# Retuned planner constants: GpSimd share of the multiply set to none, look-ahead horizon and cost weights, backlog and runway limits, and the frequency of extra VectorE passes

A Trainium2 kernel in Tile, reviewed for correctness before it was run.

## The reference

~~~python
import numpy as np
def setup_inputs():
    batch, n_q_heads, n_kv_heads, seq, head_dim = (8, 8, 2, 1024, 64)
    return {'q': np.random.randn(batch, n_q_heads, seq, head_dim).astype(np.float32) * 0.1, 'k': np.random.randn(batch, n_kv_heads, seq, head_dim).astype(np.float32) * 0.1, 'v': np.random.randn(batch, n_kv_heads, seq, head_dim).astype(np.float32) * 0.1}
def reference(q: np.ndarray, k: np.ndarray, v: np.ndarray) -> np.ndarray:
    n_q_heads = q.shape[1]
    n_kv_heads = k.shape[1]
    heads_per_group = n_q_heads // n_kv_heads
    head_dim = q.shape[-1]
    scale = 1.0 / np.sqrt(head_dim)
    output = np.zeros_like(q)
    for g in range(n_kv_heads):
        q_start = g * heads_per_group
        q_end = q_start + heads_per_group
        q_group = q[:, q_start:q_end, :, :].copy()
        k_group = k[:, g:g + 1, :, :].copy()
        v_group = v[:, g:g + 1, :, :].copy()
        scores = scale * np.matmul(q_group, k_group.transpose(0, 1, 3, 2))
        scores_max = np.max(scores, axis=-1, keepdims=True)
        attn = np.exp(scores - scores_max)
        attn = attn / (np.sum(attn, axis=-1, keepdims=True) + 1e-08)
        output[:, q_start:q_end, :, :] = np.matmul(attn, v_group)
    return output.astype(np.float32)
import numpy as _np_drawn
_drawn = setup_inputs
def setup_inputs():
    _np_drawn.random.seed(158817809)
    return _drawn()
~~~

## The kernel before

This version passed the check below.

~~~python
import math
from contextlib import ExitStack
import concourse.bass as bass
import concourse.tile as tile
from concourse import bass_utils, mybir
from concourse._compat import with_exitstack
from concourse.masks import make_identity
M_START = 5250
M_KREST = 650
M_SWAP = 1600
M_Q1 = 3400
M_QSTEP = 2700
M_WARM = 6400
M_FILL = 40000
M_IDLE = 350
M_DUMMY = 110
M_SEE = 51
M_PAIR = 226
M_PTAIL = 205
M_SWITCH = 93
M_MM = 31.2
M_PVTAIL = 180
M_ACT = 917
M_ATAIL = 107
M_FIX = 66
M_DTAIL = 80
M_DEP = 34
M_D1 = 1.042
M_D2 = 0.521
M_D4 = 0.261
M_REC = 90
M_GP = 850
M_GLATE = 1500
M_GAP = 120
M_RUNWAY = 1800
M_BACK = 2500
M_WAIT = 150
M_TOL = 100
HORIZON = 5500
W_A = .72
W_D = .28
W_P = .3
W_LAG = 0
INF = float("inf")
PB = 7
NPIECE = 8
GRAIN = 2
MXD = 2
MORE = 12
TAIL = 2
GC = 256
GQ = 2
STEPS = (("zh", M_D4), ("two", M_D4), ("mul", M_D2), ("add", M_D2))
class Chain:
    def __init__(self, id, nsteps):
        self.id, self.nsteps = id, nsteps
        self.pairs = []
        self.at = 0
        self.parts = 1
        self.cols = 1024
        self.end = 0
    def copy(self):
        c = Chain.__new__(Chain)
        c.__dict__.update(self.__dict__)
        c.pairs = self.pairs[:]
        return c
    def left(self):
        n = len(self.pairs)
        return sum(
            M_FIX + (self.cols if k == "mul" else 1024) * n * r
            for k, r in STEPS[self.at : self.nsteps]
        )
class State:
    LISTS = "nxt dcount pcnt pmax a_of mms slot aq dq out norms lastp".split()
    def copy(self):
        c = State.__new__(State)
        c.__dict__.update(self.__dict__)
        for k in self.LISTS:
            setattr(c, k, getattr(self, k)[:])
        new = {}
        def twin(ch):
            if ch is None:
                return None
            if ch.id not in new:
                new[ch.id] = ch.copy()
            return new[ch.id]
        c.chains = [twin(x) for x in self.chains]
        c.open = twin(self.open)
        c.gq = [(t, twin(x), i) for t, x, i in self.gq]
        c.heads = {k: v[:] for k, v in self.heads.items()}
        c.ev = None
        return c
    def note(self, *e):
        if self.ev is not None:
            self.ev.append(e)
class Plan:
    def __init__(self, nj, npt, nct, nyt):
        self.nj, self.npt, self.nct, self.nyt = nj, npt, nct, nyt
        self.last = (nj - 1) * NPIECE
        self.groups = [(i, min(i + PB, self.last)) for i in range(0, self.last, PB)]
        self.groups += [(self.last, self.last + NPIECE)]
        self.group_of = [g for g, (lo, hi) in enumerate(self.groups) for _ in range(lo, hi)]
        self.qready = [M_START] + [M_START + M_Q1 + M_QSTEP * j for j in range(nj - 1)]
        s = State()
        s.nxt = [0] * nj
        s.dcount = [0] * nj
        s.pcnt = [0] * nj
        s.pmax = [0] * nj
        s.a_of = [0] * nj
        s.mms = [8] * nj
        s.slot = [M_START, M_START + M_KREST, M_START + M_SWAP - 600]
        s.aq, s.dq = [], []
        s.out = [M_START, M_START]
        s.norms, s.gq = [], []
        s.tP = s.tA = M_START
        s.tD = M_START + M_SWAP
        s.tG = M_START + 9000
        s.endA, s.endD = s.tA, s.tD
        s.idleA = s.idleD = s.waste = 0
        s.mode = s.open = s.dlast = None
        s.dend = 0
        s.chains, s.heads, s.nch = [], {}, 0
        s.pc = s.done = s.a = s.used_p = s.used_c = 0
        s.lastp, s.left, s.spare = [INF] * 8, 8, None
        s.placed = 0
        s.end = False
        s.ev = []
        self.run(s)
    def ready(self, s, j, c, t):
        s.pcnt[j] += 1
        s.pmax[j] = max(s.pmax[j], t)
        if j == self.nj - 1:
            s.lastp[c] = t
    def part(self, s, ch, end):
        ch.parts -= 1
        ch.end = max(ch.end, end)
        if not ch.parts:
            for j, c in ch.pairs:
                self.ready(s, j, c, ch.end)
    def act(self, s):
        t = s.tA
        if not s.aq:
            s.tA = max(t, s.tP) + 1
        elif s.aq[0][0] > t:
            s.tA = s.aq[0][0]
        else:
            _, sl, j, c = s.aq.pop(0)
            s.note(t, "act", sl, j, c)
            s.idleA += t - s.endA
            s.tA = s.endA = t + M_ACT
            s.slot[sl] = s.tA + M_ATAIL + M_SEE
            self.ready(s, j, c, s.slot[sl])
    def gpsimd(self, s, t, j):
        g = s.placed + 1
        if 4 * g - 1 <= j < self.nj and 4 * g < self.nj:
            s.placed = g
            s.note(t, "gplace", None, g, None)
            s.tG = t + M_GP
        elif s.gq and s.gq[0][0] <= t and s.tG <= t:
            _, ch, i = s.gq.pop(0)
            s.note(t, "gmul", None, ch.id, i)
            s.tG = t + M_GP
            self.part(s, ch, s.tG + M_SEE + M_GLATE)
    def dve(self, s):
        t, nj, end = s.tD, self.nj, None
        if s.dq and s.dq[0][0] <= t:
            _, sl, j, c = s.dq.pop(0)
            n = len(STEPS) if j >= nj - TAIL else 3
            if s.open and s.open.nsteps != n:
                s.chains.append(s.open)
                s.open = None
            if s.open is None:
                s.open = Chain(s.nch, n)
                s.heads[s.nch] = []
                s.nch += 1
                s.used_c += 1
            ch = s.open
            ch.pairs.append((j, c))
            if j not in s.heads[ch.id]:
                s.heads[ch.id].append(j)
            self.gpsimd(s, t, j)
            s.note(t, "dpass", sl, (ch.id, len(ch.pairs) - 1), (j, c))
            end = t + M_FIX + 1024 * M_D1
            s.slot[sl] = end + M_DTAIL + M_SEE
            s.dlast = (ch.id, 0)
            if len(ch.pairs) == 2:
                s.chains.append(ch)
                s.open = None
        elif s.norms and s.norms[0][0] <= t and s.norms[0][1] == "rec":
            _, _, lo, hi = s.norms[0]
            s.note(t, "rec", (lo, hi), None, None)
            end = t + M_REC
            s.dlast = lo
            s.norms[0] = (end, "norm", lo, hi)
        else:
            best = None
            if s.norms and s.norms[0][0] <= t:
                late = s.dlast == s.norms[0][2]
                best = (late, 5 if late else 0, None)
            for ch in s.chains:
                late = s.dlast == (ch.id, ch.at) and ch.at in (0, 3)
                key = (late, 3 - ch.at, ch)
                if best is None or key[:2] < best[:2]:
                    best = key
            if best:
                at = max(t, s.dend + M_DEP) if best[0] else t
                ch = best[2]
                if ch is None:
                    _, _, lo, hi = s.norms.pop(0)
                    s.note(t, "norm", (lo, hi), None, None)
                    end = at + M_FIX + 64 * (hi - lo) * M_D1
                    s.out[self.group_of[lo] % 2] = end + M_DTAIL + M_SEE
                    s.dlast = None
                    s.end = s.pc == self.last and not s.left and not s.norms
                else:
                    n = len(ch.pairs)
                    kind, rate = STEPS[ch.at]
                    if kind == "zh" and GC and ch.pairs[0][0] < nj - TAIL - 3 and len(s.gq) < GQ:
                        end = at + M_FIX + 1024 * n * rate
                        s.gq += [(end + M_DTAIL + M_SEE, ch, i) for i in range(n)]
                        ch.parts += n
                        ch.cols -= GC
                    cols = ch.cols if kind == "mul" else 1024
                    s.note(t, kind, None, ch.id, n, cols)
                    end = at + M_FIX + cols * n * rate
                    ch.at += 1
                    s.dlast = (ch.id, ch.at)
                    if ch.at == ch.nsteps:
                        s.chains.remove(ch)
                        self.part(s, ch, end + M_DTAIL + M_SEE)
        if end:
            s.idleD += t - s.endD
            s.tD = s.endD = end
            s.dend = end + M_DTAIL
        else:
            s.tD = max(t, s.tP) + 1
            for q in (s.dq, s.norms):
                if q:
                    s.tD = min(s.tD, q[0][0])
    def pick_d(self, s):
        for j in range(s.a, min(self.nj, s.a + 3)):
            if s.nxt[j] < 8 and s.dcount[j] < MXD + (j % MORE == MORE // 2) and self.qready[j] <= s.tP:
                return j
        return None
    def choices(self, s):
        t, nj = s.tP, self.nj
        while s.a < nj and s.nxt[s.a] == 8:
            s.a += 1
        a = s.a
        cold = 2 if t < M_WARM else 1
        free = [x for x in (0, 1, 2) if s.slot[x] <= t]
        runway = s.tA - t + M_ACT * len(s.aq)
        slack = runway - cold * M_PAIR - M_PTAIL - (M_SWITCH if s.mode != "s" else 0)
        can_a = a < nj and len(s.aq) < 2 and self.qready[a] <= t and s.used_p < self.npt
        dj = None
        held = len({ch.id for ch in s.chains} | {x[1].id for x in s.gq})
        if not s.dq and held < self.nyt and (s.open or s.used_c < self.nct):
            if max(s.tD - t, 0) + sum(ch.left() for ch in s.chains) < M_BACK:
                dj = self.pick_d(s)
        s.free, s.dj = free, dj
        can = []
        kind = None
        if free:
            can += ["A"] * can_a + ["D"] * (dj is not None)
            if dj is not None:
                if not can_a:
                    kind = "D"
                elif len(free) > 1 or slack <= M_GAP or s.mode == "s":
                    other = min(s.slot[x] for x in (0, 1, 2) if x != free[0])
                    late = not s.aq and other > s.tA - M_PAIR - M_PTAIL + M_TOL
                    kind = "A" if late or slack <= M_PAIR else "D"
            elif can_a:
                full = len(free) > 1 or s.mode == "s"
                if slack <= M_GAP or (full and runway < M_RUNWAY):
                    kind = "A"
        pv = s.pc < self.last and (
            s.done > 0
            or (
                s.pcnt[s.pc // NPIECE] == 8
                and s.pmax[s.pc // NPIECE] <= t
                and s.out[self.group_of[s.pc] % 2] <= t
            )
        )
        wait = s.mode == "s" and any(t < x <= t + M_WAIT for x in s.slot)
        can += ["V"] * pv + ["W"] * (wait and (can_a or dj is not None))
        if kind is None:
            if wait and (dj is not None or (can_a and runway < M_RUNWAY + M_WAIT)):
                kind = "W"
            elif pv:
                kind = "V"
            elif s.left and a == nj and (free or s.spare is not None) and min(s.lastp) <= t:
                kind = "L"
            elif t < M_FILL and all(x <= t or x > t + M_IDLE for x in s.slot):
                kind = "F"
            else:
                kind = "W"
        return kind, [x for x in can if x != kind]
    def turn(self, s, mode):
        if s.mode != mode:
            s.tP += M_SWITCH
            s.waste += M_SWITCH
            s.mode = mode
    def pe(self, s, kind):
        t, nj = s.tP, self.nj
        if kind in "AD":
            self.turn(s, "s")
            sl = s.free[0]
            j = s.a if kind == "A" else s.dj
            c = s.nxt[j]
            s.nxt[j] += 1
            s.note(s.tP, "score", sl, j, c)
            s.tP += M_PAIR * (2 if t < M_WARM else 1)
            s.slot[sl] = INF
            (s.aq if kind == "A" else s.dq).append((s.tP + M_PTAIL, sl, j, c))
            if kind == "A":
                s.a_of[j] += 1
                s.used_p += 1
            else:
                s.dcount[j] += 1
                if j < nj - TAIL:
                    s.mms[j] += 1
        elif kind == "V":
            self.turn(s, "v")
            total = s.mms[s.pc // NPIECE]
            n = min(GRAIN, total - s.done)
            if total - s.done - n < 2:
                n = total - s.done
            s.note(s.tP, "pv", s.pc, s.done, n)
            s.tP += n * M_MM
            s.done += n
            if s.done == total:
                s.done = 0
                s.pc += 1
                lo, hi = self.groups[self.group_of[s.pc - 1]]
                if s.pc == hi:
                    s.out[self.group_of[lo] % 2] = INF
                    s.norms.append((s.tP + M_PVTAIL, "rec", lo, hi))
                if s.pc % NPIECE == 0:
                    j = s.pc // NPIECE - 1
                    s.used_p -= s.a_of[j]
                    for ch in list(s.heads):
                        if j in s.heads[ch]:
                            s.heads[ch].remove(j)
                        if not s.heads[ch] and not (s.open and s.open.id == ch):
                            del s.heads[ch]
                            s.used_c -= 1
        elif kind == "L":
            if s.spare is None:
                s.spare = s.free[0]
                s.slot[s.spare] = INF
            self.turn(s, "v")
            c = min(range(8), key=lambda c: s.lastp[c])
            s.lastp[c] = INF
            s.left -= 1
            s.note(s.tP, "pvl", c, s.left, None)
            s.tP += NPIECE * M_MM
            if not s.left:
                s.norms.append((s.tP + M_PVTAIL, "rec", self.last, self.last + NPIECE))
        elif kind == "F":
            s.note(s.tP, "dummy", None, None, None)
            s.tP += M_DUMMY
            s.mode = "v"
        else:
            x = min([x for x in s.slot if x > t] + [max(s.tA, t) + 1, max(s.tD, t) + 1, t + 60])
            s.tP = max(x, t + 5)
            s.waste += s.tP - t
        if s.open and not s.dq and s.a >= nj - 2 and self.pick_d(s) is None:
            s.chains.append(s.open)
            s.open = None
    def step(self, s):
        t = min(s.tP, s.tA, s.tD)
        if t > 1e6:
            raise RuntimeError("the plan does not end")
        if s.tA == t:
            self.act(s)
        elif s.tD == t:
            self.dve(s)
        else:
            return t
        return None
    def cost(self, s, kind, until):
        self.pe(s, kind)
        while min(s.tP, s.tA, s.tD) < until and not s.end:
            if self.step(s):
                self.pe(s, self.choices(s)[0])
        a = s.idleA + max(0, until - s.endA)
        d = s.idleD + max(0, until - s.endD)
        return W_A * a + W_D * d + W_P * s.waste - W_LAG * s.pc
    def run(self, s):
        while not s.end:
            t = self.step(s)
            if t is None:
                continue
            kind, others = self.choices(s)
            if others and HORIZON:
                best = self.cost(s.copy(), kind, t + HORIZON)
                for x in others:
                    c = self.cost(s.copy(), x, t + HORIZON)
                    if c < best - 1:
                        best, kind = c, x
            self.pe(s, kind)
        self.s, self.spare, self.ev = s, s.spare, s.ev
        self.end = max(s.tP, s.tA, s.tD)
        self.ev.sort(key=lambda e: e[0])
@with_exitstack
def kernel_body(
    ctx: ExitStack,
    tc: tile.TileContext,
    q: bass.AP,
    k: bass.AP,
    v: bass.AP,
    out: bass.AP,
):
    nc = tc.nc
    FP32 = mybir.dt.float32
    BF16 = mybir.dt.bfloat16
    U16 = mybir.dt.uint16
    AF = mybir.ActivationFunctionType
    ALU = mybir.AluOpType
    Sync = mybir.DependencyInfo(mybir.DependencyClass.Sync, mybir.DependencyReason.DATA)
    B, H, S, D = q.shape
    G = k.shape[1]
    HPG = H // G
    NC = S // 128
    NH = NC // 2
    HS = S // 2
    NJ = B * H
    scale = 1.0 / math.sqrt(D)
    EXP_A = scale * 128.0 / math.log(2.0)
    EXP_B = 127.0 * 128.0 - 128.0 * math.log2(1.5) - 0.1829
    NPT = 34
    NCT = 8
    NYT = 4
    plan = Plan(NJ, NPT - 2, NCT - 1, NYT - 1)
    dram = ctx.enter_context(tc.tile_pool(name="dram", bufs=1, space=bass.MemoryType.DRAM))
    kvp = ctx.enter_context(tc.tile_pool(name="kvp", bufs=1))
    ktp = ctx.enter_context(tc.tile_pool(name="ktp", bufs=4))
    qp = ctx.enter_context(tc.tile_pool(name="qp", bufs=10))
    vsp = ctx.enter_context(tc.tile_pool(name="vsp", bufs=2))
    pp = ctx.enter_context(tc.tile_pool(name="pp", bufs=NPT))
    yp = ctx.enter_context(tc.tile_pool(name="yp", bufs=NYT))
    ep = ctx.enter_context(tc.tile_pool(name="ep", bufs=NCT))
    zp = ctx.enter_context(tc.tile_pool(name="zp", bufs=NCT))
    rp = ctx.enter_context(tc.tile_pool(name="rp", bufs=4))
    banks = {
        x: ctx.enter_context(tc.tile_pool(name=x, bufs=1, space=bass.MemoryType.PSUM))
        for x in ("sp0", "sp1", "sp2", "op0", "op1")
    }
    ctx.enter_context(tc.manual_schedule())
    sps = [None] * 3
    ops = [None] * 2
    def new_slot(i):
        sps[i] = banks[f"sp{i}"].tile([128, 2, HS], FP32, name=f"sp{i}")
        return sps[i]
    def new_bank(i):
        ops[i] = banks[f"op{i}"].tile([128, 512], FP32, name=f"ops{i}")
        return ops[i]
    RING = PB * NPIECE
    ost = kvp.tile([128, RING, D], FP32, name="ost")
    va = kvp.tile([128, B * G, NH, 2, D + 1], BF16, name="va")
    warm = kvp.tile([128, HS], BF16, name="warm")
    ident = kvp.tile([128, 128], BF16, name="ident")
    nc.vector.memset(warm, 0.0)
    ones = nc.vector.memset(va[:, :, :, :, D : D + 1], 1.0)
    kt, qt, qd, kd, vs = {}, {}, {}, {}, {}
    def cast_q(j):
        b, h = divmod(j, H)
        t = dram.tile([HS, 2 * D], BF16, name=f"qd{j}")
        qd[j] = t
        if j == NJ - 1:
            return nc.gpsimd.dma_start(
                out=t.rearrange("(c p) d -> p c d", p=128), in_=rows(q[b, h], True)
            )
        return nc.gpsimd.dma_start(
            out=t.rearrange("(a x) d -> a (x d)", x=4),
            in_=q[b, h].rearrange("(a x) d -> a (x d)", x=8),
        )
    def cast_k(b, g):
        t = dram.tile([HS, 2 * D], BF16, name=f"kd{b}_{g}")
        kd[(b, g)] = t
        return nc.gpsimd.dma_start(
            out=t.rearrange("(a x) d -> a (x d)", x=4),
            in_=k[b, g].rearrange("(a x) d -> a (x d)", x=8),
        )
    def rows(x, fours=False):
        how = "(p c two) d -> p c (two d)" if fours else "(c p two) d -> p c (two d)"
        return x.rearrange(how, p=128, two=2)
    def load_v(b, g):
        t = vsp.tile([128, NH, 2 * D], FP32, name="vs")
        vs[(b, g)] = t
        return nc.sync.dma_start(out=t, in_=rows(v[b, g], b == g == 0))
    def place_v(b, g):
        return nc.gpsimd.tensor_copy(
            out=va[:, b * G + g, :, :, 0:D],
            in_=vs.pop((b, g)).rearrange("p c (two d) -> p c two d", two=2),
        )
    def turn_k(b, g):
        t = ktp.tile([128, 2, HS], BF16, name="kt")
        kt[(b, g)] = t
        nc.sync.dma_start_transpose(out=t[:, 0:1, :], in_=kd[(b, g)])
    def copy_k(b, g):
        t = kt[(b, g)]
        nc.sync.dma_start(out=t[D : 2 * D, 1, :], in_=t[0:D, 0, :])
        nc.sync.dma_start(out=t[0:D, 1, :], in_=t[D : 2 * D, 0, :])
    def turn_q(j):
        t = qp.tile([128, 1, HS], BF16, name="qt")
        qt[j] = t
        nc.sync.dma_start_transpose(out=t, in_=qd[j])
    need, pvs, done = {}, {}, {}
    places = {}
    for t, kind, x, j, *_ in plan.ev:
        if kind == "score":
            need.setdefault(j, t)
        if kind == "pv":
            pvs.setdefault(x // NPIECE, t)
        if kind == "gplace":
            places[j] = t
    f32 = {x: kvp.tile([128, NH, 2 * D], FP32, name=f"{x}32") for x in "kq"}
    b16 = {x: kvp.tile([128, NH, 2 * D], BF16, name=f"{x}16") for x in "kq"}
    kt[(0, 0)] = ktp.tile([128, 2, HS], BF16, name="kt")
    qt[0] = qp.tile([128, 1, HS], BF16, name="qt")
    k0, q0 = kt[(0, 0)], qt[0]
    def load(e, x, lo, hi):
        src = {"q": q, "k": k}[x][0, 0]
        return e.dma_start(out=f32[x][:, lo:hi], in_=rows(src, True)[:, lo:hi])
    load(nc.sync, "k", 0, 1)
    load(nc.scalar, "q", 0, NH)
    rest = load(nc.sync, "k", 1, NH)
    tc.add_manual_dep(rest.ins, ones.ins.name, Sync, reason="loads in time, not sooner")
    cast_q(1)
    make_identity(nc, ident)
    cast_q(2)
    new_bank(0)
    new_bank(1)
    def dummy(n, cols):
        for _ in range(n):
            nc.tensor.matmul(
                ops[1][:, 0:cols], lhsT=warm[:, 0:128], rhs=warm[:, 0:cols], start=True, stop=True
            )
    dummy(6, HS)
    dummy(1, 128)
    def place(e, x, lo, hi):
        to, src = b16[x][:, lo:hi], f32[x][:, lo:hi]
        if e is nc.vector:
            return e.tensor_copy(out=to, in_=src)
        return e.activation(out=to, in_=src, func=AF.Copy)
    place(nc.vector, "k", 0, 1)
    ins = place(nc.scalar, "q", 0, 2)
    place(nc.vector, "q", 2, NH)
    tc.add_manual_dep(load_v(0, 0).ins, ins.ins.name, Sync, reason="loads in time, not sooner")
    s0, s1, s2 = new_slot(0), new_slot(1), new_slot(2)
    def turn(x, lo, hi, to):
        for c in range(lo, hi):
            nc.tensor.matmul(
                to[:, c * 128 : (c + 1) * 128], lhsT=b16[x][:, c, :], rhs=ident,
                start=True, stop=True,
            )
    turn("q", 0, 2, s1[:, 0])
    turn("q", 2, NH, s0[:, 1])
    turn("k", 0, 1, s0[:, 0])
    h = HS // 2
    nc.scalar.activation(out=q0[:, 0, 0:h], in_=s1[:, 0, 0:h], func=AF.Copy)
    nc.vector.tensor_copy(out=q0[:, 0, h:HS], in_=s0[:, 1, h:HS])
    nc.vector.tensor_copy(out=k0[:, 0, 0:128], in_=s0[:, 0, 0:128])
    place(nc.scalar, "k", 1, NH)
    def rest_k0():
        turn("k", 1, NH, s2[:, 0])
        for lo, hi in ((128, 256), (256, HS)):
            nc.vector.tensor_copy(out=k0[:, 0, lo:hi], in_=s2[:, 0, lo:hi])
    def swap_k0():
        for c in range(NH):
            for half in range(2):
                lo = half * D
                nc.tensor.matmul(
                    ops[0][lo : lo + D, c * 128 : (c + 1) * 128],
                    lhsT=b16["k"][:, c, D - lo : 2 * D - lo], rhs=ident, start=True, stop=True,
                )
        nc.vector.tensor_copy(out=k0[:, 1, :], in_=ops[0])
    turn_q(1)
    ev = list(plan.ev)
    n = len(ev)
    for j in range(NJ):
        b, h = divmod(j, H)
        at = need[j]
        g = h // HPG
        if h % HPG == 0 and j:
            ev.append((at - 19000, "ck", None, (b, g), None))
            ev.append((at - 12500, "tk", None, (b, g), None))
            ev.append((at - 4000, "cp", None, (b, g), None))
            ev.append((places[j // HPG] - 8000, "lv", None, (b, g), None))
        if j == 0:
            ev.append((M_START + 100, "pl", None, (b, g), None))
        if j > 2:
            ev.append((at - 18000, "cq", None, j, None))
        if j > 1:
            ev.append((at - 11000, "tq", None, j, None))
    for x in [e for e in plan.ev if e[1] == "norm"]:
        lo, hi = x[2]
        for j in range(NJ - 1):
            if lo < (j + 1) * NPIECE <= hi:
                ev.append((x[0] + 700, "store", None, j, None))
        if lo >= plan.last:
            ev.append((x[0] + 1, "store", None, NJ - 1, None))
    order = {id(e): i for i, e in enumerate(ev)}
    ev.sort(key=lambda e: (e[0], order[id(e)]))
    pt, yt, et, zt, where = {}, {}, {}, {}, {}
    now = None
    where_s = {}
    exps, stores = [], []
    def flat(t):
        return t.bitcast(BF16).rearrange("p i a b -> p i (a b)")
    def terms(j, par):
        for ci in range(NC):
            c = ci if par == 0 else (ci + NH) % NC
            if (j, c) in where:
                ch, i = where[(j, c)]
                if j < NJ - TAIL:
                    yield ci, et[ch].bitcast(BF16)[:, i, par, :]
                yield ci, zt[ch].bitcast(BF16)[:, i, par, :]
            elif (j, c) in pt:
                yield ci, pt[(j, c)][:, par, :]
    begun = [e[0] for e in ev if e[1] in ("gmul", "gplace")]
    casts = []
    vec, gps = None, None
    def cast(kind, j):
        ins = cast_k(*j) if kind == "ck" else cast_q(j)
        if now:
            tc.add_manual_dep(ins.ins, now.ins.name, Sync, reason="loads in time, not sooner")
    for when, kind, x, j, c, *cols in ev:
        if casts and casts[0][0] < when - 3000:
            cast(*casts.pop(0)[1:])
        if kind in ("ck", "cq"):
            if gps is None or not GC:
                cast(kind, j)
            else:
                casts.append((when, kind, j))
        elif kind in ("gmul", "gplace"):
            if kind == "gplace":
                gps = place_v(*divmod(j, G))
            else:
                z = flat(zt[j])[:, c, 1024 - GC :]
                gps = nc.gpsimd.tensor_tensor(
                    out=z, in0=flat(yt[j])[:, c, 1024 - GC :], in1=z, op=ALU.mult
                )
            tc.add_manual_dep(gps.ins, vec.ins.name, Sync, reason="VectorE needs the port before")
            later = [t for t in begun if t > when]
            if casts and (not later or later[0] > when + 2300):
                cast(*casts.pop(0)[1:])
        elif kind == "tk":
            turn_k(*j)
        elif kind == "cp":
            copy_k(*j)
        elif kind == "tq":
            turn_q(j)
        elif kind == "lv":
            load_v(*j)
        elif kind == "pl":
            place_v(*j)
        elif kind == "score":
            b, h = divmod(j, H)
            t = kt[(b, h // HPG)]
            where_s[(j, c)] = new_slot(x)
            for half in range(2):
                lo = half * D
                ci = (c + NH * half) % NC
                now = nc.tensor.matmul(
                    sps[x][:, half, :],
                    lhsT=t[lo : lo + D, c // NH, ci % NH * 128 : (ci % NH + 1) * 128],
                    rhs=qt[j][lo : lo + D, 0, :],
                    start=True,
                    stop=True,
                )
            if len(where_s) == 1:
                rest_k0()
                swap_k0()
        elif kind == "act":
            p = pp.tile([128, 2, HS], BF16, name="pt")
            pt[(j, c)] = p
            exps.append(nc.scalar.activation(out=p, in_=where_s[(j, c)], func=AF.Exp, scale=scale))
            if len(exps) % (NPT - 6) == 0:
                tc.add_manual_dep(
                    exps[-1].ins, exps[-6].ins.name, Sync, reason="buffers written before"
                )
        elif kind == "dpass":
            ch, i = j
            where[c] = j
            if i == 0:
                yt[ch] = yp.tile([128, 2, 2, HS], U16, name="yt")
            vec = nc.vector.tensor_scalar(
                out=yt[ch][:, i, :, :], in0=where_s[c],
                scalar1=EXP_A, scalar2=EXP_B, op0=ALU.mult, op1=ALU.add,
            )
        elif kind == "zh":
            zt[j] = zp.tile([128, 2, 2, HS], U16, name="zt")
            vec = nc.vector.tensor_scalar(
                out=zt[j][:, 0:c], in0=yt[j][:, 0:c], scalar1=0x7F, scalar2=0x3F00,
                op0=ALU.bitwise_and, op1=ALU.bitwise_or,
            )
        elif kind == "two":
            et[j] = ep.tile([128, 2, 2, HS], U16, name="et")
            vec = ins = nc.vector.tensor_scalar(
                out=et[j][:, 0:c], in0=yt[j][:, 0:c], scalar1=0x7F80, scalar2=None,
                op0=ALU.bitwise_and,
            )
            while stores and stores[0][0] < when - 10000:
                tc.add_manual_dep(ins.ins, stores.pop(0)[1].ins.name, Sync, reason="old stores")
        elif kind == "mul":
            z = flat(zt[j])[:, 0:c, 0 : cols[0]]
            vec = nc.vector.tensor_tensor(
                out=z, in0=flat(yt[j])[:, 0:c, 0 : cols[0]], in1=z, op=ALU.mult
            )
        elif kind == "add":
            z = zt[j].bitcast(BF16)[:, 0:c]
            vec = nc.vector.tensor_tensor(
                out=z, in0=et[j].bitcast(BF16)[:, 0:c], in1=z, op=ALU.add
            )
        elif kind == "pv":
            job, piece = divmod(x, NPIECE)
            b, h = divmod(job, H)
            qs, par = divmod(piece, 2)
            lo = x % PB * (D + 1)
            every = list(terms(job, par))
            if x == plan.groups[plan.group_of[x]][0] and j == 0:
                new_bank(plan.group_of[x] % 2)
            for i in range(j, j + c):
                ci, p = every[i]
                nc.tensor.matmul(
                    ops[plan.group_of[x] % 2][:, lo : lo + D + 1],
                    lhsT=p[:, qs * 128 : (qs + 1) * 128],
                    rhs=va[:, b * G + h // HPG, ci % NH, ci // NH, :],
                    start=(i == 0),
                    stop=(i == len(every) - 1),
                )
        elif kind == "dummy":
            dummy(1, 128)
        elif kind == "pvl":
            b, h = divmod(NJ - 1, H)
            first = j == NC - 1
            if first:
                new_slot(plan.spare)
            for i in range(NPIECE):
                par = i % 2
                every = [
                    (ci, p) for ci, p in terms(NJ - 1, par) if ci == (x if par == 0 else (x + NH) % NC)
                ]
                lo = i % 4 * (D + 1)
                for n, (ci, p) in enumerate(every):
                    nc.tensor.matmul(
                        sps[plan.spare][:, i // 4, lo : lo + D + 1],
                        lhsT=p[:, i // 2 * 128 : (i // 2 + 1) * 128],
                        rhs=va[:, b * G + h // HPG, ci % NH, ci // NH, :],
                        start=(first and i % 4 == 0 and n == 0),
                        stop=(j == 0 and n == len(every) - 1),
                        skip_group_check=True,
                    )
        elif kind in ("rec", "norm"):
            lo, hi = x
            n = hi - lo
            r = lo % RING
            if lo < plan.last:
                o = ops[plan.group_of[lo] % 2][:, 0 : n * (D + 1)]
                o = o.rearrange("p (s d) -> p s d", d=D + 1)
                sums = o[:, :, D]
            else:
                o2 = sps[plan.spare][:, :, 0 : 4 * (D + 1)]
                o2 = o2.rearrange("p b (s d) -> p b s d", d=D + 1)
                sums = o2[:, :, :, D]
            if kind == "rec":
                rec = rp.tile([128, NPIECE], FP32, name="rec")
                to = rec[:, 0:n]
                if lo >= plan.last:
                    to = to.rearrange("p (b s) -> p b s", b=2)
                vec = nc.vector.reciprocal(out=to, in_=sums)
            else:
                to, by = ost[:, r : r + n, :], rec[:, 0:n].unsqueeze(2).to_broadcast([128, n, D])
                if lo < plan.last:
                    o = o[:, :, 0:D]
                else:
                    o = o2[:, :, :, 0:D]
                    to = to.rearrange("p (b s) d -> p b s d", b=2)
                    by = by.rearrange("p (b s) d -> p b s d", b=2)
                vec = nc.vector.tensor_tensor(out=to, in0=o, in1=by, op=ALU.mult)
        elif kind == "store":
            b, h = divmod(j, H)
            r = j * NPIECE % RING
            ins = nc.sync.dma_start(
                out=rows(out[b, h], j in (0, NJ - 1)),
                in_=ost[:, r : r + NPIECE, :].rearrange("p (s two) d -> p s (two d)", two=2),
            )
            stores.append((when, ins))
_INS = ['q', 'k', 'v']
_OUTS = [((8, 8, 1024, 64), 'float32')]
def kernel(**inputs):
    import numpy as _np
    import concourse.bacc as _bacc
    import concourse.tile as _tile
    from concourse import mybir as _mybir
    from concourse.bass_utils import run_bass_kernel_spmd as _run
    nc = _bacc.Bacc("TRN2", target_bir_lowering=False, num_devices=1)
    arrays, args = {}, []
    for name in _INS:
        a = _np.ascontiguousarray(inputs[name])
        if a.dtype.kind in "iu":
            a = a.astype(_np.int64)
        arrays[f"in_{name}_dram"] = a
        args.append(nc.dram_tensor(f"in_{name}_dram", a.shape, _mybir.dt.from_np(a.dtype), kind="ExternalInput").ap())
    for i, (shape, dtype) in enumerate(_OUTS):
        dt = _mybir.dt.from_np(_np.dtype(dtype))
        args.append(nc.dram_tensor(f"out_{i}_dram", shape, dt, kind="ExternalOutput").ap())
    with _tile.TileContext(nc) as tc:
        kernel_body(tc, *args)
    r = _run(nc, [arrays], core_ids=[0])
    got = tuple(r.results[0][f"out_{i}_dram"] for i in range(len(_OUTS)))
    return got[0]
~~~

## The change

The kernel plans the whole attention schedule in Python, then emits it in that order under manual scheduling. This version gives the polynomial multiply of the VectorE exponential entirely to VectorE (`GC = 0`), so, apart from `make_identity`, GpSimd only places V and issues the casting DMAs. The look-ahead is lengthened to 9000 ns, weighted toward ScalarE idle time, and no longer charges for TensorE switching. A third VectorE tile per head becomes rarer (`MORE = 32`), since VectorE now carries the full multiply.

~~~diff
--- before.py
+++ after.py
@@ -29,27 +29,27 @@
 M_D2 = 0.521
 M_D4 = 0.261
 M_REC = 90
 M_GP = 850
-M_GLATE = 1500
+M_GLATE = 2000
 M_GAP = 120
-M_RUNWAY = 1800
-M_BACK = 2500
+M_RUNWAY = 2200
+M_BACK = 3000
 M_WAIT = 150
-M_TOL = 100
-HORIZON = 5500
-W_A = .72
+M_TOL = 0
+HORIZON = 9000
+W_A = 1.0
 W_D = .28
-W_P = .3
+W_P = 0
 W_LAG = 0
 INF = float("inf")
 PB = 7
 NPIECE = 8
 GRAIN = 2
 MXD = 2
-MORE = 12
+MORE = 32
 TAIL = 2
-GC = 256
+GC = 0
 GQ = 2
 STEPS = (("zh", M_D4), ("two", M_D4), ("mul", M_D2), ("add", M_D2))
 class Chain:
     def __init__(self, id, nsteps):
~~~

## The check

The check is the build for the chip, then a run in the instruction-level simulator with its race detector on. The run must end, and the outputs must be finite and agree with the reference within bounds. The ways it can end:

A. it passes
B. a data race: two accesses to the same memory (SBUF, PSUM or DRAM) that nothing orders, a PSUM bank conflict among them
C. a semaphore race: a wait that different increments can meet, or an increment or clear that is not ordered with a wait and can change what the wait sees
D. deadlock or hang: instructions wait on each other for ever, whether the build finds the cycle, the simulator stops, or the run times out
E. NaN or inf turns up in an output or on the way
F. wrong values: finite, but they differ from the reference by more than the check allows
G. a read of memory that was never written or still holds another tile's data, or an access out of bounds
H. the build refuses the kernel: no space, an operand or instruction that the hardware rules do not allow, or a check of the builder such as low-precision accumulation
I. the chip stops the program with an error

## The review, before the run

The device instructions keep their form. What changes is the order in which `plan.ev` emits them, and that no `gmul` event exists. The risk is therefore any place where correctness rests on the plan's timing instead of on a tracked dependency.

**GC = 0 paths.** `if kind == "zh" and GC and ...` never queues work, so `ch.parts` stays 1 and `ch.cols` stays 1024. `mul` then covers `0:1024`, a form that late chains already used. `gpsimd()` still notes `gplace` on passes with `j >= 4*g - 1`, so `places` is filled and V is placed before the PV of job 4g. `vec` is set by then. `if gps is None or not GC: cast(kind, j)` casts at once, 7 µs of plan time before the matching `tq`. Safe.

**SBUF slots.** `used_p` is limited to 32 against 34 `pt` buffers, and `used_c` to 7 against 8 for `et`/`zt`. `held < nyt` allows 3 `yt` against 4. A count drops only after the releasing `pv` or `mul` has been noted, so every slot wait points to an earlier instruction. `qt` has 10 buffers for about five live jobs. No cycle found.

**Score banks.** `s.slot[sl] = INF` lasts until `act` or `dpass`, so `new_slot` always follows the previous reader. Tile orders the accesses.

**PV banks.** `new_bank` runs on the first matmul of a group, after `s.out[...] <= t`, which is finite only once that bank's norm is noted. Each piece begins with `start=(i == 0)`; pieces run one after another in disjoint 65-column ranges.

**Least trusted: the filler matmul.** `dummy(1, 128)` writes zeros into `ops[1][:, 0:cols]`. Planner choice `F` tests only `t < M_FILL` (40000) and the score slots, never whether `ops[1]` holds finished pieces. If `F` falls while an odd group's finished pieces await `rec`, the first piece's sum becomes 0, its reciprocal inf and the product NaN. Tile would see only an ordered overwrite on TensorE.

`F` needs `pv` false, which after PV starts means a job boundary with the next job unready, or a wait for a bank. At `pc = 8`, piece 7 is live in `ops[1]`; at `pc = 24`, pieces 21 to 23 are. At 16 and 32, the danger is only an odd group whose norm is not yet emitted.

The old GpSimd multiply could not start before `M_START + 9000` and added `M_GLATE`, so job 0 became ready near 19 µs and TensorE stayed well behind. Now job 0 is ready near 14.5 µs, so the margin shrinks.

Hand-stepping the default policy from 5250, with plausible look-ahead picks, gives:
- Job 0's PV ends near 19.1 to 19.8 µs; job 1 is ready at 17.2 to 18.0.
- Job 1's PV ends near 24.5 to 25.2; job 2 is ready at 23.3 to 23.9.
- Job 2's PV ends near 29.8 to 30.2; job 3 is ready at 29.7 to 30.3. This one is close to zero, of either sign.
- Job 3's PV ends near 35.3; job 4 is ready near 33.7.
- Job 4's PV ends past 40 µs, where `F` is off.

TensorE needs about 2496 (PV) + 1808 (scores) + 1116 (switches) = 5420 ns per job, against 6 × 917 = 5502 on ScalarE, so it gains little. `W_P = 0` lets the look-ahead accept extra switches, which slows TensorE further and widens the margin. `F` also requires no score slot to free within 350 ns. A hit is possible but not the likelier case.

**Output ring, stores.** 56 pieces is eight groups; a job's store is emitted long before its ring slots are rewritten, and Tile tracks the overlap.

**Plan termination.** Extra passes fall on jobs 16 and 48 only. Odd pairing between them is covered by `pick_d` reaching `a + 2`, and the tail flush closes an open chain. Planning work grows less than twofold.

**Numerics.** There are slightly fewer approximated tiles than before; the approximation itself is unchanged.

Chances: A 0.67, B 0.03, C 0.01, D 0.04, E 0.12, F 0.07, G 0.02, H 0.03, I 0.01.

Forecast: A.

## The result

The version produced NaN or inf.

~~~text
NonfiniteError: rec_804 has 8192 nonfinite elements, 14.285714285714285%
~~~

## The repair

A later version passed the same check. Against the failing version:

~~~diff
--- before.py
+++ after.py
@@ -290,11 +290,13 @@
                 kind = "V"
             elif s.left and a == nj and (free or s.spare is not None) and min(s.lastp) <= t:
                 kind = "L"
-            elif t < M_FILL and all(x <= t or x > t + M_IDLE for x in s.slot):
+            elif t < M_FILL and all(x <= t or x > t + M_IDLE for x in s.slot + [self.other(s, t)]):
                 kind = "F"
             else:
                 kind = "W"
         return kind, [x for x in can if x != kind]
+    def other(self, s, t):
+        return 0 if s.out[1 - self.group_of[s.pc] % 2] <= t else t + 1
     def turn(self, s, mode):
         if s.mode != mode:
             s.tP += M_SWITCH
@@ -357,7 +359,7 @@
             if not s.left:
                 s.norms.append((s.tP + M_PVTAIL, "rec", self.last, self.last + NPIECE))
         elif kind == "F":
-            s.note(s.tP, "dummy", None, None, None)
+            s.note(s.tP, "dummy", 1 - self.group_of[s.pc] % 2, None, None)
             s.tP += M_DUMMY
             s.mode = "v"
         else:
@@ -532,10 +534,11 @@
     cast_q(2)
     new_bank(0)
     new_bank(1)
-    def dummy(n, cols):
+    def dummy(n, cols, bank=1):
         for _ in range(n):
             nc.tensor.matmul(
-                ops[1][:, 0:cols], lhsT=warm[:, 0:128], rhs=warm[:, 0:cols], start=True, stop=True
+                ops[bank][:, 0:cols], lhsT=warm[:, 0:128], rhs=warm[:, 0:cols],
+                start=True, stop=True,
             )
     dummy(6, HS)
     dummy(1, 128)
@@ -732,7 +735,7 @@
                     stop=(i == len(every) - 1),
                 )
         elif kind == "dummy":
-            dummy(1, 128)
+            dummy(1, 128, x)
         elif kind == "pvl":
             b, h = divmod(NJ - 1, H)
             first = j == NC - 1
~~~

## Which parts matter

Each of these was run through the same check:

- only the part of the repair at lines 298 to 298 (from `def turn(self, s, mode):`) of the failing version: produced NaN or inf, as before
- only the part of the repair at lines 360 to 360 (from `s.note(s.tP, "dummy", None, None, None)`) of the failing version: produced NaN or inf, as before
- only the part of the repair at lines 535 to 538 (from `def dummy(n, cols):`) of the failing version: produced NaN or inf, as before
- the repair without its part at lines 293 to 293 (from `elif t < M_FILL and all(x <= t or x > t + M_IDLE for x in s.slot):`) of the failing version: gave wrong values ("output 0 (8, 8, 1024, 64): relative error 6.668e-02 (under 2e-2 is asked for); farthest at (0, 1, 876, 31): 0.0 for 0.010273915715515614")
- the repair without its part at lines 735 to 735 (from `dummy(1, 128)`) of the failing version: passed the check

## Why

The fault is the filler matmul. The planner picks it with `elif t < M_FILL and all(x <= t or x > t + M_IDLE for x in s.slot):`, which looks only at the time and the three score slots. The emitter answers with `dummy(1, 128)`, which writes `ops[1][:, 0:cols]` from `warm`, a tile of zeros. No line asks, before a filler, whether `ops[1]` holds finished pieces that still await `rec` and `norm`.

`F` is reached only when `pv` is false. With `done > 0`, `pv` is true, so no piece is half accumulated when a filler falls. Finished pieces of an odd group can still be in `ops[1]`, however. The filler overwrites columns 0 to 127. Tile keeps the emitted order, so this is an ordered overwrite and not a race.

The numbers in the message fit. The first piece of a group has values in columns 0 to 63 and its sum in column 64. The second has its sum in column 129, which the filler misses. One sum of seven becomes 0, and `nc.vector.reciprocal` gives inf in that column of `rec`. In `norm`, `rec` is read as `to_broadcast([128, n, D])`, which is 128 × 7 × 64 = 57344 elements. One column of seven is 128 × 64 = 8192 elements, or 14.2857%.

The runs of parts point to the place. The repair without its change at line 293 has the failing version's plan, but sends each filler to the bank that the current group does not use.
- Its worst error is at (0, 1, 876, 31). By `rows`, row 876 is c = 3, p = 54, two = 0, which is piece 6 of job 1, or x = 14.
- That is the first piece of group 2, in bank 0. The value is exactly 0.0 and finite, so the filler fell between that group's `rec` and its `norm`.
- A filler aimed at bank 0 while group 2 is unfinished means `pc` is in group 3 (21 to 27). There `pv` can be false at `pc` = 24, where job 3 is not ready. At `pc` = 21 it can be false only if bank 1 is still awaited. In that second case the filler would follow group 1's norm and do no harm in `ops[1]`.

So the likely event in the failing version is a filler at `pc` = 24, with pieces 21 to 23 finished in `ops[1]`. The message does not name the group, so another odd group may have been the one caught.

The repair has two halves that belong together. The change at 293, with `other`, refuses `F` until the bank that the current group does not use has been normalised: otherwise `other` returns `t + 1`, which fails the test. The changes at 360, 535 and 735 carry that bank to the matmul. Together they cure the fault, because the bank tested is the bank written, and it receives no new piece until `pc` leaves the current group.

Separately they are weaker. The parts at 298, 360 and 535 alone change nothing. Without 293 a filler hits the bank that the current group does not use before that bank's `norm`. Without 735 the check passes, but the filler still goes to `ops[1]` while an odd group may be filling it. As far as the check shows, that version's plan puts no filler in a harmful place.

The hazard was already in the passing version. The new constants moved the plan. Which of them moved it was not run.

## On a chip

Yes: the overwrite is in the emitted program and ordered by dependencies, so a chip would also lose the first piece's values and sum, and most of a finished second piece. This rests on the code and on the PSUM page of the Trainium skill, by which a first matmul of a group overwrites the elements it writes; what the chip's reciprocal returns for 0 is not shown.

## The review in hindsight

The review named the cause: the filler matmul, the unguarded `ops[1]`, a sum of 0, an inf reciprocal, and pieces 21 to 23 at `pc = 24`. It then forecast A and gave E 0.12.

The step that failed was "A hit is possible but not the likelier case." It rested on hand-stepped times, among them a margin at job 3 that the review itself called "close to zero, of either sign", and on the claim that `W_P = 0` "slows TensorE further and widens the margin", which no line establishes. The look-ahead takes an option that lowers its weighted cost by more than 1, so its effect on one job boundary cannot be read from a rate per job.

The code offered no guard: the `F` condition reads `s.slot` and never `s.out`. With one margin close to zero and no line to close the suspicion, E deserved much more than 0.12. `Plan` is deterministic arithmetic, so its `dummy`, `pv`, `rec` and `norm` events decide the matter without the device.

## What to carry to other kernels

When planner constants change, list every instruction whose safety rests on when the plan places it and not on a condition in the code; here warm-up matmuls into a shared accumulator bank. A filler write that the plan can place over live data needs a test on the very buffer that it writes: testing the bank that the current group does not use while writing a fixed one passed here on the one plan that was run, and choosing the bank without a test gave wrong values. Dependency tracking orders such a write but does not tell that it destroys live data, and an earlier pass with other constants says nothing about the new order.
